# A change to a kernel

A Trainium2 kernel in raw Bass. Each change is traced through the code before it is run; then its result is given, and at the end why.

## The inputs

From the reference program:

~~~python
D_MODEL = 1024
BATCH = 1
SEQ = 512
DEPTH = 1
DEC_BATCH = 1
DEC_SEQ = 32
PAST_LEN = 128
CHUNK = 64
CONV_WIDTH = 31
D_CONV = D_MODEL
D_GMLP = D_MODEL
GMLP_CHUNK = 128
GMLP_GROUPS = 8
GMLP_GROUP_DIM = D_GMLP // GMLP_GROUPS
N_GROUPS = 4
EXPERTS_PER_GROUP = 8
N_EXPERTS = N_GROUPS * EXPERTS_PER_GROUP
TOP_K = 2
D_EXPERT = D_MODEL // 4
D_IN = 2 * D_CONV + 2 * D_GMLP + 2 * D_MODEL
EPS = 1e-6
kernel_name = "hybrid_conv_gmlp_hmoe_stream_step"
_drawn_inputs = setup_inputs
def setup_inputs(seed: int = 0) -> dict:
    key = jax.random.key(seed)
    ks = jax.random.split(key, 40)
    f32 = jnp.float32
    nrm = lambda k, shape, s: jax.random.normal(k, shape, f32) * s
    L = DEPTH
    return {
        "x_prompt": nrm(ks[0], (BATCH, SEQ, D_MODEL), 1.0),
        "x_sample": nrm(ks[1], (DEC_BATCH, DEC_SEQ, D_MODEL), 1.0),
        "cache_conv": nrm(ks[2], (L, DEC_BATCH, CONV_WIDTH - 1, D_CONV), 1.0),
        "c_prompt": nrm(ks[3], (BATCH, D_MODEL), 1.0),
        "c_sample": nrm(ks[4], (DEC_BATCH, D_MODEL), 1.0),
        "w_ada": nrm(ks[5], (L, D_MODEL, 6 * D_MODEL), 0.5 * D_MODEL ** -0.5),
        "b_ada": nrm(ks[6], (L, 6 * D_MODEL), 0.02),
        "g_norm1": 1.0 + nrm(ks[7], (L, D_MODEL), 0.02),
        "g_norm2": 1.0 + nrm(ks[8], (L, D_MODEL), 0.02),
        "w_in": nrm(ks[9], (L, D_MODEL, D_IN), D_MODEL ** -0.5),
        "b_in": nrm(ks[10], (L, D_IN), 0.02),
        "conv_w": nrm(ks[11], (L, CONV_WIDTH, D_CONV), CONV_WIDTH ** -0.5),
        "conv_b": nrm(ks[12], (L, D_CONV), 0.02),
        "ln_g": 1.0 + nrm(ks[13], (L, D_CONV), 0.02),
        "ln_b": nrm(ks[14], (L, D_CONV), 0.02),
        "w_a": nrm(ks[15], (L, D_CONV, D_MODEL), D_CONV ** -0.5),
        "v_ln_g": 1.0 + nrm(ks[16], (L, D_GMLP), 0.02),
        "v_ln_b": nrm(ks[17], (L, D_GMLP), 0.02),
        "w_s": nrm(ks[18], (L, GMLP_GROUPS, GMLP_CHUNK, GMLP_CHUNK), GMLP_CHUNK ** -0.5),
        "b_s": 1.0 + nrm(ks[19], (L, GMLP_GROUPS, GMLP_CHUNK), 0.1),
        "w_b": nrm(ks[20], (L, D_GMLP, D_MODEL), D_GMLP ** -0.5),
        "w_o": nrm(ks[21], (L, D_MODEL, D_MODEL), D_MODEL ** -0.5),
        "w_rg": nrm(ks[22], (L, D_MODEL, N_GROUPS), D_MODEL ** -0.5),
        "b_rg": nrm(ks[23], (L, N_GROUPS), 0.01),
        "w_re": nrm(ks[24], (L, D_MODEL, N_EXPERTS), D_MODEL ** -0.5),
        "b_re": nrm(ks[25], (L, N_EXPERTS), 0.01),
        "w_gate": nrm(ks[26], (L, N_EXPERTS, D_MODEL, D_EXPERT), D_MODEL ** -0.5),
        "w_up": nrm(ks[27], (L, N_EXPERTS, D_MODEL, D_EXPERT), D_MODEL ** -0.5),
        "w_down": nrm(ks[28], (L, N_EXPERTS, D_EXPERT, D_MODEL), D_EXPERT ** -0.5),
        "g_final": 1.0 + nrm(ks[29], (D_MODEL,), 0.02),
        "w_ada_f": nrm(ks[30], (D_MODEL, 2 * D_MODEL), 0.5 * D_MODEL ** -0.5),
        "b_ada_f": nrm(ks[31], (2 * D_MODEL,), 0.02),
    }
def setup_inputs(seed=0):
    import zlib
    import numpy as np
    out = dict(_drawn_inputs(seed))
    spreads = {}
    factors = {'g_norm2': 5.136,
     'b_in': 2.748,
     'conv_b': 8.0,
     'ln_g': 8.0,
     'ln_b': 8.0,
     'v_ln_g': 2.842,
     'v_ln_b': 2.873,
     'b_s': 4.05,
     'b_rg': 8.0,
     'b_re': 8.0,
     'g_final': 8.306,
     'b_ada_f': 2.812}
    for name, (base, spread) in spreads.items():
        noise = np.random.default_rng([zlib.crc32(name.encode()), seed]).standard_normal(out[name].shape)
        drawn = base * np.exp(spread * noise) if base else spread * noise
        out[name] = __import__('jax').numpy.asarray(drawn.astype(out[name].dtype))
    for name, factor in factors.items():
        out[name] = (out[name] * factor).astype(out[name].dtype)
    return out
~~~

## The kernel

This version passes the check below. Parts that the changes do not touch are left out, as marked.

~~~python
from contextlib import ExitStack
import numpy as np
import concourse.bass as bass
from concourse import mybir
F32 = mybir.dt.float32
F32R = mybir.dt.float32r
I32 = mybir.dt.int32
BF16 = mybir.dt.bfloat16
U32 = mybir.dt.uint32
ALU = mybir.AluOpType
ACT = mybir.ActivationFunctionType
AX = mybir.AxisListType.X
# ... lines 13 to 28 left out
NG, EPG, NE = 4, 8, 32
# ... lines 30 to 33 left out
NSTATIC, NWIDE = 4, 5
NDYN = NE - NSTATIC
NPAIR = (NDYN - NWIDE + 1) // 2
OWN = NSTATIC // 2 + NWIDE + NPAIR
# ... lines 38 to 41 left out
NLOG = NG + NE
# ... lines 43 to 49 left out
def build(nc, a, y_out, hist_p_out, hist_s_out, v_out):
    with ExitStack() as ctx:
# ... lines 52 to 56 left out
        def split_parts(name, at, *dims):
# ... lines 58 to 60 left out
            with ExitStack() as place:
                if at:
                    place.enter_context(nc.sbuf_tensor(f"{name}_before", [P, at], F32))
# ... lines 64 to 71 left out
        def halves_of(at, n):
            with ExitStack() as place:
                place.enter_context(nc.sbuf_tensor("b3_before", [P, at], F32))
                return place.enter_context(nc.sbuf_tensor("b3", [P, n], BF16))[:, :]
        b3 = halves_of(O_X + KT * T, D)
        arena = sb("arena", [P, ARENA])
# ... lines 78 to 99 left out
        before = view(O_U + 2560, P)
# ... lines 101 to 202 left out
        dve_step = sem("dve_step")
# ... lines 204 to 214 left out
        x1_ready, x1_sd, h2_ready, h2_ps, h2_copied = (sem(n) for n in ("x1_ready", "x1_sd", "h2_ready", "h2_ps", "h2_copied"))
        h2_stored = [sem("h2_stored0"), sem("h2_stored1")]
        log_ps, log_ready, e_ready, oh_ready, rank_ps, tab_ready, tab_ps = (sem(n) for n in ("log_ps", "log_ready", "e_ready", "oh_ready", "rank_ps", "tab_ready", "tab_ps"))
        routed = sem("routed")
        tokens_known = sem("tokens_known")
        own_tab, own_ps, owned = sem("own_tab"), sem("own_ps"), sem("owned")
        gu_full = [sem(f"gu_full{r}") for r in range(4)]
        wd_full = [sem(f"wd_full{r}") for r in range(4)]
        g_idx, s_idx = sem("g_idx"), sem("s_idx")
        gathered = [sem("gathered0"), sem("gathered1")]
        scattered = [sem("scattered0"), sem("scattered1")]
        t_ps, hg_ready, gu_done, sil_ready, he_ready, he_ps, het_ready, down_done = (sem(n) for n in ("t_ps", "hg_ready", "gu_done", "sil_ready", "he_ready", "he_ps", "het_ready", "down_done"))
        experts_done, weighed, f_sample = sem("experts_done"), sem("weighed"), sem("f_sample")
        g2_in, g2_scaled, g2_ready, y_dve = sem("g2_in"), sem("g2_scaled"), sem("g2_ready"), sem("y_dve")
        fin_in, pair_in = sem("fin_in"), [sem(f"pair_in{t}") for t in range(TT)]
        f_sum, f_sd, f_out, f_stored = (sem(n) for n in ("f_sum", "f_sd", "f_out", "f_stored"))
        OHs = sb("OHs", [P, TT, NE], BF16)
        iotaI = sb("iotaI", [P, SLOTS], I32)
        iota = sb("iota", [P, SLOTS])
        tokidI = sb("tokidI", [P, TT], I32)
        tokid = sb("tokid", [P, TT])
        valid = sb("valid", [P, TT])
        steps = sb("steps", [P, STEPS])
        lg = table(TT, NLOG)
        one_g = table(TT, NG)
        one_e = table(2, TT, EPG)
        lsel = table(2, TT, EPG)
        prod = table(2 * TT, NE)
        scr = table(TT, EPG)
        mx = table(4, TT)
        diffs = table(TT, NG + 1)
        exps = table(TT, NG + 1)
        vals = table(3, 2, TT)
        OH = table(2, TT, NE)
        rank = table(2, TT)
        cmp = table(NE, STEPS)
        cum = table(2, 2 * NE)
        outside = table(2, TT)
        ovs = table(2, TT)
        eid = table(2, TT)
        q8 = table(2 * TT, STEPS)
        rev = table(1, EPG)
        q = table(2, TT)
        tile = table(2, TT)
        off = table(2, TT)
        TOH = table(2 * TT, UNITS)
        FOH = table(2 * TT, CAP)
        R = table(2 * TT, 2 * 3 * TILES)
        un = table(TILES)
        key = table(1, NDYN)
        higher = table(NDYN, NDYN)
        place = table(8, NDYN)
        base = table(3, NE)
        owned_by = table(2, NE)
        revn = table(1, NE)
        own_col = table(2)
        is_wide = table(2, TT)
        assert at_w[0] <= ARENA
        NCONST = 14 + STEPS
        block = ctx.enter_context(nc.Block())
        def cnt(i, c, per=1, more=0):
            return c * per + more if i is None else i * per + (c * per + more)
        def col(i, c):
            return slice(c, c + 1) if i is None else ds(i + c, 1)
        def slot(t):
            return (t + 1) % 2
        def tiles(eng, first, last, step, peeled=0):
            peeled += (last + 1 - first - peeled) % 2
            for t in range(first, first + peeled):
                step(None, t, slot(t))
            first += peeled
            if first <= last:
                with eng.Fori(0, (last + 1 - first) // 2) as half:
                    i = half * 2
                    for m in range(2):
                        step(i, first + m, slot(first + m))
        def some_overflow(eng):
            eng.wait_ge(owned, 1)
            n = eng.value_load(owner[0:1, UNITS:UNITS + 1], min_val=0, max_val=OVER)
            return eng.If(n > 2 * (ALWAYS - OWN))
# ... lines 295 to 301 stand in the diff
        LOADS = len(last_use)
        def unit_of(n):
            t = min(t for t, ns in enumerate(in_tile) if n in ns)
            return 2 * (t - 1) + in_tile[t].index(n)
        def uses(n):
            return n // 4 + 1
        def later(t):
            return 2 if t % 2 == 1 else 0, -3 if t % 2 == 1 else -2
        def full(eng, n):
            eng.wait_ge(w_full[n % 2], 32 * (n // 2 - 1))
        U_A, U_V, U_U, U_G, U_YB, U_YA, U_O = 4, 12, 14, 18, 26, 30, 34
        Q_A, Q_U = 4, 12
        NGATE = 2 * KT
        NB, EARLY = 12, 3
        V_ORDER = [(0, 0), (1, 0), None, (2, 0), (3, 0), (0, 1), (1, 1), (2, 1), (3, 1)]
        V_BANK = [0, 1, 2, 4, 5, 0, 1, 2, 3]
        w_ada = a["w_ada"][0].rearrange("(k p) n -> p k n", p=P)
        w_adaf = a["w_ada_f"].rearrange("(k p) n -> p k n", p=P)
        w_in = a["w_in"][0].rearrange("(k p) n -> p k n", p=P)
        w_a = a["w_a"][0].rearrange("(k p) n -> p k n", p=P)
        w_b = a["w_b"][0].rearrange("(k p) n -> p k n", p=P)
        w_o = a["w_o"][0].rearrange("(k p) n -> p k n", p=P)
        w_gate = a["w_gate"][0].rearrange("e (p k) n -> e p (k n)", p=P)
        w_up = a["w_up"][0].rearrange("e (p k) n -> e p (k n)", p=P)
        w_down = a["w_down"][0].rearrange("e (k p) n -> e p k n", p=P)
        b_adaf = a["b_ada_f"].rearrange("(o n) -> o n", o=1)
        @block.sync
        def _(sp):
            for t in range(4):
                sp.dma_start(x[:, t, :], a["x_prompt"][0, t * P:(t + 1) * P, :]).then_inc(x_in[t], 16)
            sp.dma_start(x[0:NSAMPLE, 4, :], a["x_sample"][0]).then_inc(x_in[4], 16)
            for n in range(4):
                sp.dma_start(W1[n], w_ada[:, :, n * BLK:(n + 1) * BLK]).then_inc(ada1_in[n], 16)
            def half_load(n, src, col0):
                sp.wait_ge(w_used, n - 1)
                for m in range(2):
                    sp.dma_start(W[n % 2][:, 4 * m:4 * m + 4, :], src[:, 4 * m:4 * m + 4, col0:col0 + BLK]).then_inc(w_full[n % 2], 16)
            def unit_load(n, cols, src=w_in):
                sp.wait_ge(w_used, n - 1 if n >= U_A + 2 else n - 3)
                for m in range(2):
                    sp.dma_start(WP[n % 2][:, m], src[:, :, cols[m]:cols[m] + P]).then_inc(w_full[n % 2], 16)
            for n in range(KT):
                unit_load(U_A + n, (n * P, D + n * P))
            for n in range(2):
                half_load(U_V + n, w_in, 3 * D + n * BLK)
            for n in range(4):
                unit_load(U_U + n, [2 * D + (2 * n + m) * P for m in range(2)])
            for n in range(8):
                c0 = 5 * D if n < 4 else 4 * D
                unit_load(U_G + n, [c0 + (2 * (n % 4) + m) * P for m in range(2)])
            def branch_load(q):
                unit_load(U_YB + q, [(2 * (q % 4) + m) * P for m in range(2)], w_b if q < 4 else w_a)
            def mod_of(m):
                return (w_ada, a["b_ada"], (4 + m) * BLK) if m < 8 else (w_adaf, b_adaf, (m - 8) * BLK)
            def load_mod(m):
                src, bias, c0 = mod_of(m)
                sp.dma_start(AW[m % 2], src[:, :, c0:c0 + BLK]).then_inc(mod_in[m % 2], 16)
            def load_bias(m):
                src, bias, c0 = mod_of(m)
                sp.dma_start(brow[:, m % 2, :], bias[:, c0:c0 + BLK].to_broadcast([2, BLK])).then_inc(bias_in[m % 2], 16)
            def mod_vec(n, rows, s):
                return mod[s:s + 1, n * D:(n + 1) * D].to_broadcast([rows, D])
            branch_load(0)
            branch_load(1)
            sp.wait_ge(gated, KT)
            load_mod(0)
            sp.wait_ge(w_used, U_YB)
            load_mod(1)
            load_bias(0)
            load_bias(1)
            for j in range(NGATE):
                if j % 2 == 1 and j // 2 + 2 < 8:
                    branch_load(j // 2 + 2)
                if 3 <= j < 3 + NB - 2:
                    sp.wait_ge(mod_ps, j - 2)
                    load_mod(j - 1)
                if 4 <= j < 4 + NB:
                    m = j - 4
                    sp.wait_ge(mod_added, m + 1)
                    sp.dma_start(mod[:, (4 + m) * BLK:(5 + m) * BLK], mrow[:, m % 2, :]).then_inc(mod_stored[m % 2], 16)
# ... lines 382 to 417 left out
            def load_owned(at, r):
                at = slice(at, at + 1) if isinstance(at, int) else ds(at, 1)
                e = sp.value_load(owner[0:1, at], min_val=0, max_val=NE - 1)
# ... lines 421 to 453 left out
        def _(pe):
# ... lines 455 to 684 left out
            for t in range(TT):
                for s in range(t + 1):
                    pe.matmul(PS[:, 1, t * NE:(t + 1) * NE], beforeB[:, :] if s == t else onesB[:, :], OHs[:, s, :],
                              start=(s == 0), stop=(s == t))
            for s in range(TT):
                last = pe.matmul(PS[:, 1, TT * NE:(TT + 1) * NE], onesB[:, :], OHs[:, s, :], start=(s == 0), stop=(s == TT - 1))
# ... lines 691 to 782 left out
        def _(act):
# ... lines 784 to 830 left out
            act.dma_start(brb[:, NG:NLOG], a["b_re"].to_broadcast([P, NE])).then_inc(rt_in, 16)
# ... lines 832 to 962 left out
            def load_d(at, r):
                at = slice(at, at + 1) if isinstance(at, int) else ds(at, 1)
                e = act.value_load(owner[0:1, at], min_val=0, max_val=NE - 1)
# ... lines 966 to 1002 left out
        def _(dve):
            steps_done = [0]
            def then(ins):
                steps_done[0] += 1
                ins.then_inc(dve_step, 1)
                dve.wait_ge(dve_step, steps_done[0])
            def soon(ins):
                steps_done[0] += 1
                ins.then_inc(dve_step, 1)
# ... lines 1012 to 1021 left out
            soon(dve.tensor_reduce(pick[:, :], ident[:, :].rearrange("p (q c) -> p c q", c=NSAMPLE)[:, 0:2, :], AX, ALU.add))
# ... lines 1023 to 1053 left out
            for s in range(2):
                ins = dve.scalar_tensor_tensor(out=S1[:, s, :], in0=VT[:, COL_MOD + 2 * KT + s:COL_MOD + 4 * KT:2], scalar=1.0,
# ... lines 1056 to 1068 left out
            for r in range(3):
                dve.tensor_copy(b3[32 * r:32 * r + 1, :], rest).then_inc(bias_split, 1)
                if r < 2:
                    dve.wait_ge(bias_split, r + 1)
                    then(dve.tensor_copy(piece, b3[32 * r:32 * r + 1, :]))
                    then(dve.tensor_tensor(rest, rest, piece, ALU.subtract))
            def tile_of(buf, j, c0, n):
                return buf[:, ds(j, 1), c0:c0 + n].rearrange("p o t -> p (o t)")
            def low_u(n):
                for m in range(2):
                    dve.wait_ge(gw_high, 2 * n + m + 1)
                    dve.tensor_tensor(wL2[n % 2][:, m], WP[n % 2][:, m], wH2[n % 2][:, m], ALU.subtract).then_inc(u_split, 1)
            for i in range(0, KT, 2):
# ... lines 1082 to 1099 left out
                if i == 2:
                    dve.wait_ge(g_high, KT)
                    for j in range(KT):
                        dve.tensor_tensor(gL[:, j, :], hT[:, j, :], gH[:, j, :], ALU.subtract).then_inc(g_split, 1)
                if i == 4:
                    low_u(0)
            def add_tiles(src):
                dve.wait_ge(dve_step, steps_done[0])
                for j in range(1, KT):
                    ins = dve.tensor_tensor(rstdc[:, :], src[:, 0, :] if j == 1 else rstdc[:, :], src[:, j, :], ALU.add)
# ... lines 1110 to 1126 left out
            for t in (3, 4, 0, 1, 2):
                w = WIDTH[t]
                vt = v[0:w, t, :]
                ins = dve.tensor_scalar(vt, vt, mv[0:w, t, 0:1], vsd[0:w, t:t + 1], ALU.subtract, ALU.mult)
# ... lines 1131 to 1137 left out
            for j in range(KT):
                dve.tensor_tensor(two(cv[:, j, :]), two(cv[:, j, :]), PS[:, 6:8, 0:CH], ALU.subtract).then_inc(centred, 1)
# ... lines 1140 to 1160 left out
            def low_of(first, before, src, dst):
                for j in range(first, KT):
                    dve.wait_ge(y_high, before + j - first + 1)
                    dve.tensor_tensor(dst[:, j, 0:T], src[:, j, 0:T], yH[:, j, :], ALU.subtract).then_inc(y_split, 1)
# ... lines 1165 to 1180 left out
            def add_bias(m):
# ... lines 1182 to 1186 left out
                for q in range(4):
                    ins = dve.tensor_tensor(mrow[:, b, :], PS[NSAMPLE * q:NSAMPLE * q + 2, 4 + b, :], mrow[:, b, :] if q else brow[:, b, :], ALU.add)
# ... lines 1189 to 1194 left out
            for j in range(EARLY):
                dve.tensor_copy(yH[:, j, :], uT[:, j, :]).then_inc(y_copied, 1)
                dve.wait_ge(y_copied, j + 1)
                dve.tensor_tensor(uL[:, j, 0:T], uT[:, j, 0:T], yH[:, j, :], ALU.subtract).then_inc(y_split, 1)
# ... lines 1199 to 1224 left out
                dve.wait_ge(x1_ready, t + 1)
                dve.wait_ge(x1_sd, t + 1)
                then(dve.reciprocal(rs[0:w, t:t + 1], sd[0:w, t:t + 1]))
                if t >= 2:
                    dve.wait_ge(h2_ps, t - 1)
                    dve.wait_ge(h2_stored[t % 2], 16 * (t // 2))
                then(dve.scalar_tensor_tensor(out=h2[0:w, t % 2, :], in0=x[0:w, t, :], scalar=rs[0:w, t:t + 1], in1=a2b[s][0:w, :],
                                              op0=ALU.mult, op1=ALU.mult))
                if t == 0:
                    dve.wait_ge(mb2_in, 32)
                dve.tensor_tensor(h2[0:w, t % 2, :], h2[0:w, t % 2, :], sh2b[s][0:w, :], ALU.add).then_inc(h2_ready, 1)
            def wide(ap, *shape):
                return ap.to_broadcast(list(shape))
            def first_one(out, logits, n, best):
                then(dve.tensor_reduce(best, logits, AX, ALU.max))
                then(dve.tensor_tensor(scr[:, :, 0:n], logits, wide(best.unsqueeze(2), P, TT, n), ALU.is_equal))
                then(dve.tensor_tensor(scr[:, :, 0:n], scr[:, :, 0:n], wide(rev[:, 0:1, EPG - n:EPG], P, TT, n), ALU.mult))
                then(dve.tensor_reduce(mx[:, 3, :], scr[:, :, 0:n], AX, ALU.max))
                then(dve.tensor_tensor(out, scr[:, :, 0:n], wide(mx[:, 3, :].unsqueeze(2), P, TT, n), ALU.is_equal))
            soon(dve.tensor_scalar(rev[:, 0, :], iota[:, 0:EPG], -1.0, float(EPG), ALU.mult, ALU.add))
            for k in range(2):
                soon(dve.tensor_scalar(vals[:, 0, k, :], tokid[:, :], 1.0, None, ALU.add))
                soon(dve.tensor_scalar(vals[:, 1, k, :], tokid[:, :], 1.0, float(k * T + 1), ALU.mult, ALU.add))
                soon(dve.tensor_scalar(outside[:, k, :], valid[:, :], -float(UNITS), float(UNITS), ALU.mult, ALU.add))
            soon(dve.memset(cum, 0.0))
            soon(dve.tensor_scalar(revn[:, 0, :], iota[:, 0:NE], -1.0, float(NE - 1), ALU.mult, ALU.add))
            soon(dve.tensor_copy(base[:, 0, :], iota[:, 0:NE]))
            soon(dve.memset(base[:, 1, :], 0.0))
            soon(dve.tensor_scalar(own_col[:, 1:2], tokid[:, 0:1], -2.0 * OWN, None, ALU.add))
            then(dve.memset(lg, 0.0))
            dve.wait_ge(log_ps, 1)
            soon(dve.tensor_tensor(lg[:, 0:4, :], PS[:, 4, 0:4 * NLOG].rearrange("p (t n) -> p t n", n=NLOG),
                                   wide(brb[:, :].unsqueeze(1), P, 4, NLOG), ALU.add))
            then(dve.tensor_tensor(lg[0:NSAMPLE, 4, :], PS[0:NSAMPLE, 4, 4 * NLOG:5 * NLOG], brb[0:NSAMPLE, :], ALU.add))
            groups = lg[:, :, 0:NG]
            first_one(one_g, groups, NG, mx[:, 0, :])
            soon(dve.tensor_tensor(diffs[:, :, 0:NG], groups, wide(mx[:, 0, :].unsqueeze(2), P, TT, NG), ALU.subtract))
            picked = prod.rearrange("p (g t) e -> p g t e", g=2)
            for g in range(NG):
                one = wide(one_g[:, :, g:g + 1], P, TT, EPG)
                (then if g == NG - 1 else soon)(
                    dve.tensor_tensor(picked[:, 0, :, g * EPG:(g + 1) * EPG], lg[:, :, NG + g * EPG:NG + (g + 1) * EPG], one, ALU.mult))
            then(dve.tensor_tensor(picked[:, 1, :, 0:2 * EPG], picked[:, 0, :, 0:2 * EPG], picked[:, 0, :, 2 * EPG:NE], ALU.add))
            then(dve.tensor_tensor(lsel[:, 0], picked[:, 1, :, 0:EPG], picked[:, 1, :, EPG:2 * EPG], ALU.add))
            first_one(one_e[:, 0], lsel[:, 0], EPG, mx[:, 1, :])
            then(dve.scalar_tensor_tensor(out=lsel[:, 1], in0=one_e[:, 0], scalar=-3.0e38, in1=lsel[:, 0], op0=ALU.mult, op1=ALU.add))
            first_one(one_e[:, 1], lsel[:, 1], EPG, mx[:, 2, :])
            dve.tensor_tensor(diffs[:, :, NG], mx[:, 2, :], mx[:, 1, :], ALU.subtract).then_inc(log_ready, 1)
            then(dve.tensor_tensor(one_g, one_g, wide(valid[:, :].unsqueeze(2), P, TT, NG), ALU.mult))
            for g in range(NG):
                for k in range(2):
                    ins = dve.tensor_tensor(OH[:, k, :, g * EPG:(g + 1) * EPG], one_e[:, k], wide(one_g[:, :, g:g + 1], P, TT, EPG), ALU.mult)
                    (then if (g, k) == (NG - 1, 1) else soon)(ins)
            dve.tensor_tensor(OHs[:, :, :], OH[:, 0], OH[:, 1], ALU.add).then_inc(oh_ready, 1)
            pair_oh = OH.rearrange("p k t e -> p (k t) e")
            flat = {n: ap.rearrange("p a b -> p (a b)") for n, ap in
                    (("rank", rank), ("ovs", ovs), ("eid", eid), ("q", q), ("tile", tile), ("off", off), ("outside", outside), ("is_wide", is_wide))}
            def dot(out, with_e):
                then(dve.tensor_tensor(prod, pair_oh, wide(with_e.unsqueeze(1), P, 2 * TT, NE), ALU.mult))
                then(dve.tensor_reduce(out, prod, AX, ALU.add))
            dve.wait_ge(e_ready, 1)
            then(dve.tensor_reduce(mx[:, 0, :], exps[:, :, 0:NG], AX, ALU.add))
            then(dve.scalar_tensor_tensor(out=mx[:, 0, :], in0=exps[:, :, NG], scalar=1.0, in1=mx[:, 0, :], op0=ALU.add, op1=ALU.mult))
            then(dve.reciprocal(vals[:, 2, 0, :], mx[:, 0, :]))
            soon(dve.tensor_tensor(vals[:, 2, 1, :], vals[:, 2, 0, :], exps[:, :, NG], ALU.mult))
            dve.wait_ge(rank_ps, 1)
            earlier = PS[:, 1, 0:TT * NE].rearrange("p (t e) -> p t e", e=NE)
            for k in range(2):
                soon(dve.tensor_tensor(prod[:, k * TT:(k + 1) * TT, :], OH[:, k], earlier, ALU.mult))
            then(dve.tensor_tensor(cmp, wide(PS[:, 1, TT * NE:(TT + 1) * NE].unsqueeze(2), P, NE, STEPS),
                                   wide(steps[:, :].unsqueeze(1), P, NE, STEPS), ALU.is_gt))
            soon(dve.scalar_tensor_tensor(out=key[:, 0, :], in0=PS[:, 1, TT * NE + NSTATIC:(TT + 1) * NE], scalar=float(NE), in1=revn[:, 0, NSTATIC:NE],
                                          op0=ALU.mult, op1=ALU.add))
            soon(dve.tensor_reduce(cum[:, 0, NE:2 * NE], cmp, AX, ALU.add))
            then(dve.tensor_reduce(flat["rank"], prod, AX, ALU.add))
            then(dve.tensor_tensor(higher, wide(key[:, 0:1, :], P, NDYN, NDYN), wide(key[:, 0, :].unsqueeze(2), P, NDYN, NDYN), ALU.is_gt))
            rnk, right, alone, j, low, both, add, first = (place[:, n, :] for n in range(8))
            then(dve.tensor_reduce(j, higher, AX, ALU.add))
            soon(dve.tensor_scalar(first, j, 1.0, None, ALU.is_lt))
            then(dve.scalar_tensor_tensor(out=rnk, in0=j, scalar=float(NWIDE), in1=j, op0=ALU.is_ge, op1=ALU.add))
# ... lines 1305 to 1318 stand in the diff
            while step < NE:
                then(dve.tensor_tensor(cum[:, 1 - at, NE:2 * NE], cum[:, at, NE:2 * NE], cum[:, at, NE - step:2 * NE - step], ALU.add))
                at, step = 1 - at, 2 * step
            upto, before_it = cum[:, at, NE:2 * NE], cum[:, at, NE - 1:2 * NE - 1]
            soon(dve.scalar_tensor_tensor(out=owned_by[:, 0, :], in0=base[:, 1, :], scalar=-64.0, in1=base[:, 0, :], op0=ALU.mult, op1=ALU.add))
            then(dve.scalar_tensor_tensor(out=base[:, 2, :], in0=before_it, scalar=2.0 * OWN - 1.0, in1=base[:, 1, :], op0=ALU.add, op1=ALU.subtract))
            then(dve.scalar_tensor_tensor(out=owned_by[:, 0, :], in0=owned_by[:, 0, :], scalar=tokid[:, 0:1], in1=iota[:, 0:NE], op0=ALU.is_equal, op1=ALU.mult))
            then(dve.scalar_tensor_tensor(out=owned_by[:, 1, :], in0=upto, scalar=own_col[:, 1:2], in1=owned_by[:, 0, :], op0=ALU.is_le, op1=ALU.add))
            soon(dve.tensor_reduce(own_col[:, 0:1], owned_by[:, 1, :], AX, ALU.add))
            dot(flat["ovs"], base[:, 2, :])
            dve.sem_inc(own_tab)
            soon(dve.tensor_scalar(flat["off"], flat["eid"], 128.0, None, ALU.is_ge))
            then(dve.tensor_tensor(q8, wide(flat["rank"].unsqueeze(2), P, 2 * TT, STEPS), wide(steps[:, :].unsqueeze(1), P, 2 * TT, STEPS), ALU.is_ge))
            then(dve.scalar_tensor_tensor(out=flat["is_wide"], in0=flat["eid"], scalar=64.0, in1=flat["off"], op0=ALU.is_ge, op1=ALU.add))
            soon(dve.scalar_tensor_tensor(out=flat["eid"], in0=flat["is_wide"], scalar=-64.0, in1=flat["eid"], op0=ALU.mult, op1=ALU.add))
            then(dve.tensor_reduce(flat["q"], q8, AX, ALU.add))
            soon(dve.scalar_tensor_tensor(out=flat["off"], in0=flat["q"], scalar=-float(CAP), in1=flat["rank"], op0=ALU.mult, op1=ALU.add))
            soon(dve.tensor_tensor(flat["ovs"], flat["ovs"], flat["eid"], ALU.subtract))
            then(dve.tensor_tensor(flat["is_wide"], flat["q"], flat["is_wide"], ALU.is_gt))
            soon(dve.tensor_tensor(flat["eid"], flat["eid"], flat["outside"], ALU.add))
            then(dve.tensor_tensor(flat["ovs"], flat["ovs"], flat["is_wide"], ALU.mult))
            then(dve.tensor_tensor(flat["eid"], flat["eid"], flat["q"], ALU.add))
            then(dve.tensor_tensor(flat["tile"], flat["eid"], flat["ovs"], ALU.add))
            soon(dve.tensor_tensor(FOH, wide(flat["off"].unsqueeze(2), P, 2 * TT, CAP), wide(iota[:, 0:CAP].unsqueeze(1), P, 2 * TT, CAP), ALU.is_equal))
            then(dve.tensor_tensor(TOH, wide(flat["tile"].unsqueeze(2), P, 2 * TT, UNITS), wide(iota[:, 0:UNITS].unsqueeze(1), P, 2 * TT, UNITS), ALU.is_equal))
            def rows_of_table(n):
                what = vals[:, n].rearrange("p k t -> p (k t)")
                for h in range(2):
                    at = (3 * h + n) * TILES
                    ins = dve.tensor_tensor(R[:, :, at:at + TILES], TOH[:, :, h::2], wide(what.unsqueeze(2), P, 2 * TT, TILES), ALU.mult)
                    if h == 0 or n == 1:
                        soon(ins)
                    else:
                        ins.then_inc(tab_ready, 1)
            rows_of_table(0)
            rows_of_table(1)
            rows_of_table(2)
            soon(dve.tensor_copy(owner[0:1, UNITS:UNITS + 1], upto[0:1, NE - 1:NE]))
            dve.wait_ge(tab_ps, 1)
            then(dve.tensor_scalar(un[0:SLOTS, :], PS[0:SLOTS, 2, 0:TILES], 0.0, 4096.0, ALU.is_equal, ALU.mult))
            dve.scalar_tensor_tensor(out=tokI[:, :], in0=PS[0:SLOTS, 2, 0:TILES], scalar=-1.0, in1=un[0:SLOTS, :],
                                     op0=ALU.add, op1=ALU.add).then_inc(tokens_known, 1)
            dve.wait_ge(tab_ps, 2)
            then(dve.tensor_copy(wsel[:, 0, :], PS[0:SLOTS, 6, TILES:2 * TILES]))
            then(dve.scalar_tensor_tensor(out=wsel[:, 1, :], in0=PS[0:SLOTS, 2, 0:TILES], scalar=float(NPROMPT + 1), in1=wsel[:, 0, :],
                                          op0=ALU.is_ge, op1=ALU.mult))
            soon(dve.tensor_tensor(wsel[:, 0, :], wsel[:, 0, :], wsel[:, 1, :], ALU.subtract))
            dve.wait_ge(tokens_known, 1)
            dve.scalar_tensor_tensor(out=pairI[:, :], in0=PS[0:SLOTS, 6, 0:TILES], scalar=-1.0, in1=un[0:SLOTS, :],
                                     op0=ALU.add, op1=ALU.add).then_inc(routed, 1)
            dve.wait_ge(routed, 1)
            dve.wait_ge(own_ps, 1)
            then(dve.tensor_scalar(owner[0:1, 0:UNITS], PS[0:1, 3, 0:UNITS], float(NE - 1), None, ALU.min))
            dve.sem_inc(owned)
            def take_rows(i, t, b):
                dve.wait_ge(t_ps, cnt(i, t))
                dve.tensor_copy(hG[:, b, 512:1024], PS[:, 1, :]).then_inc(hg_ready, 1)
            def gate_hidden(i, t):
                dve.wait_ge(sil_ready, cnt(i, t))
                dve.tensor_tensor(he, PS[:, 2, DE:2 * DE], sil, ALU.mult).then_inc(he_ready, 1)
            def take_hidden(i, t):
                dve.wait_ge(he_ps, cnt(i, t))
                dve.tensor_copy(heT.rearrange("p k s -> p (k s)"), PS[:, 3, 0:2 * SLOTS]).then_inc(het_ready, 1)
            def select_g2(i, t, b):
                dve.wait_ge(g2_scaled, cnt(i, t))
                dve.scalar_tensor_tensor(out=gsel[b], in0=g2b[1], scalar=wsel[:, 1, col(i, t - 1)], in1=gsel[b],
                                         op0=ALU.mult, op1=ALU.add).then_inc(g2_ready, 1)
            def weigh(i, t, b):
                dve.wait_ge(g2_ready, cnt(i, t))
                dve.wait_ge(down_done, cnt(i, t))
                if t >= 3:
                    dve.wait_ge(scattered[b], cnt(i, t, 8, -8 * (1 + b)))
                dve.tensor_tensor(Y[:, b, :], PS[:, 4 + 2 * b:6 + 2 * b, :].rearrange("p h n -> p (h n)"), gsel[b], ALU.mult).then_inc(y_dve, 1)
            def expert_tile(i, t, b):
                gate_hidden(i, t)
                take_rows(i, t + 1, 1 - b)
                weigh(i, t - 1, 1 - b)
                take_hidden(i, t)
                select_g2(i, t, b)
            def expert_tiles(first, last, peeled):
# ... lines 1399 to 1434 left out
        def _(pool):
# ... lines 1436 to 1440 left out
            pool.affine_select(out=ident[:, :], in_=ident[:, :], compare_op=ALU.not_equal, fill=1.0, base=0,
                               pattern=[[-1, P]], channel_multiplier=1).then_inc(consts, 1)
            pool.affine_select(out=before, in_=before, compare_op=ALU.is_gt, fill=0.0, base=0,
                               pattern=[[1, P]], channel_multiplier=-1).then_inc(consts, 1)
            pool.affine_select(out=valid[:, :], in_=valid[:, :], compare_op=ALU.is_gt, fill=0.0, base=T,
                               pattern=[[-P, TT]], channel_multiplier=-1).then_inc(consts, 1)
            pool.iota(iotaI[:, :], pattern=[[1, SLOTS]], base=0, channel_multiplier=0).then_inc(consts, 1)
            pool.iota(tokidI[:, :], pattern=[[P, TT]], base=0, channel_multiplier=1).then_inc(consts, 1)
# ... lines 1449 to 1453 left out
            for m in range(STEPS):
                pool.memset(steps[:, m:m + 1], float(CAP * (m + 1))).then_inc(consts, 1)
            pool.memset(aF[:, :, 0:HIST], 0.0).then_inc(aF_written, 4)
            pool.wait_ge(ws_in, 16)
            for h in range(KT):
                pool.affine_select(out=wsR[:, h, :], in_=wsR[:, h, :], compare_op=ALU.is_ge, fill=0.0, base=0,
                                   pattern=[[-1, P]], channel_multiplier=1).then_inc(ws_masked, 1)
            def low_gate(q):
                for m in range(2):
                    pool.wait_ge(gw_high, KT + 2 * q + m + 1)
                    pool.tensor_tensor(wL2[q % 2][:, m], WP[q % 2][:, m], wH2[q % 2][:, m], ALU.subtract).then_inc(gw_split, 1)
# ... lines 1465 to 1543 left out
~~~

## The check

Each version is built for the chip and then run in the instruction-level simulator with its race detector on. The run must end, and the outputs must be finite and agree with the reference within bounds. A version can fail by a data race, a semaphore race, a deadlock, NaN or inf, wrong values, a read of memory that it has not written, or a refusal by the build. The simulator fills memory that was never written with NaN and refuses most reads of bytes that still belong to an earlier tile.

## Change 1, to the kernel above

~~~diff
--- before.py
+++ after.py
@@ -295,7 +295,7 @@
         in_tile = [[]]
         for t in range(1, ALWAYS + 1):
             first = in_tile[-1][-1] + 1 if t > 1 else 0
-            alone = 2 < t <= 2 + 2 * NWIDE and t % 2 == 1
+            alone = t in (3, 7, 10, 13, 16)
             again = t == 4
             in_tile.append([first] if alone else [first - again, first + 1 - again])
         last_use = {n: t for t, ns in enumerate(in_tile) for n in ns}
@@ -1305,14 +1305,21 @@
             soon(dve.tensor_scalar(right, rnk, float(NWIDE + NPAIR), None, ALU.is_ge))
             then(dve.tensor_scalar(alone, rnk, float(NWIDE), None, ALU.is_lt))
             soon(dve.tensor_tensor(base[:, 1, NSTATIC:NE], alone, first, ALU.add))
-            soon(dve.scalar_tensor_tensor(out=add, in0=alone, scalar=float(4 * NWIDE - 2), in1=right, op0=ALU.mult, op1=ALU.add))
             then(dve.scalar_tensor_tensor(out=j, in0=right, scalar=-float(NPAIR), in1=rnk, op0=ALU.mult, op1=ALU.add))
-            then(dve.tensor_scalar(low, j, 4.0, -float(4 * NWIDE - 6), ALU.mult, ALU.add))
-            soon(dve.tensor_tensor(cum[:, 0, NE:2 * NE], cum[:, 0, NE:2 * NE], base[:, 1, :], ALU.subtract))
-            then(dve.tensor_scalar(both, j, 2.0, 4.0, ALU.mult, ALU.add))
-            soon(dve.tensor_scalar(cum[:, 0, NE:2 * NE], cum[:, 0, NE:2 * NE], 0.0, None, ALU.max))
-            soon(dve.scalar_tensor_tensor(out=add, in0=base[:, 1, NSTATIC:NE], scalar=64.0, in1=add, op0=ALU.mult, op1=ALU.add))
-            then(dve.tensor_tensor(both, both, low, ALU.min))
+            soon(dve.scalar_tensor_tensor(out=add, in0=base[:, 1, NSTATIC:NE], scalar=64.0, in1=right, op0=ALU.mult, op1=ALU.add))
+            soon(dve.tensor_scalar(low, j, 4.0, 10.0, ALU.mult, ALU.add))
+            soon(dve.tensor_scalar(both, j, 2.0, 6.0 - 2 * NWIDE, ALU.mult, ALU.add))
+            soon(dve.tensor_scalar(rnk, j, float(NWIDE + 3), None, ALU.is_ge))
+            then(dve.tensor_tensor(cum[:, 0, NE:2 * NE], cum[:, 0, NE:2 * NE], base[:, 1, :], ALU.subtract))
+            soon(dve.scalar_tensor_tensor(out=add, in0=first, scalar=-2.0, in1=add, op0=ALU.mult, op1=ALU.add))
+            soon(dve.tensor_tensor(low, low, alone, ALU.mult))
+            soon(dve.scalar_tensor_tensor(out=rnk, in0=j, scalar=float(NWIDE + 7), in1=rnk, op0=ALU.is_ge, op1=ALU.add))
+            soon(dve.tensor_scalar(right, j, float(NWIDE + 5), None, ALU.is_ge))
+            then(dve.tensor_scalar(cum[:, 0, NE:2 * NE], cum[:, 0, NE:2 * NE], 0.0, None, ALU.max))
+            soon(dve.tensor_tensor(add, add, low, ALU.add))
+            then(dve.scalar_tensor_tensor(out=right, in0=j, scalar=float(NWIDE + 9), in1=right, op0=ALU.is_ge, op1=ALU.add))
+            then(dve.tensor_tensor(rnk, rnk, right, ALU.add))
+            then(dve.scalar_tensor_tensor(out=both, in0=rnk, scalar=2.0, in1=both, op0=ALU.mult, op1=ALU.add))
             then(dve.tensor_tensor(base[:, 0, NSTATIC:NE], both, add, ALU.add))
             dot(flat["eid"], base[:, 0, :])
             at, step = 0, 1
~~~

### Trace

1. Hunks in order.
 - Hunk 1: `alone` in the `in_tile` builder goes from odd t in 3..12 to `t in (3, 7, 10, 13, 16)`. It touches `in_tile`, `last_use`, `LOADS` and `unit_of`, hence which weight load n (ring slot n % 4) each tile uses.
 - Hunk 2: the DVE arithmetic for `base[:, 0, NSTATIC:NE]` is rewritten. It touches rows of `place` (rnk, right, alone, j, low, both, add, first), `base` and `cum`, all in SBUF. Only `dve_step` is involved; no PSUM bank, tag or shape changes.

2. Constants: NE=32, NSTATIC=4, NWIDE=5, NDYN=28, NPAIR=(28-5+1)//2=12, OWN=2+5+12=19, so 38 owned units. The formula must name the same units as the builder.

3. Hunk 1 by hand.
 - t=1 [0,1], t=2 [2,3], t=3 [4], t=4 (`again`) [4,5], t=5 [6,7], t=6 [8,9], t=7 [10].
 - t=8 [11,12], t=9 [13,14], t=10 [15], t=11 [16,17], t=12 [18,19], t=13 [20].
 - t=14 [21,22], t=15 [23,24], t=16 [25], t=17 [26,27], t=18 [28,29], t=19 [30,31].
 The old list also reached [26,27] at t=17 and [30,31] at t=19, so `LOADS` is unchanged for any ALWAYS of 19 or more. The value of ALWAYS is left out.

4. Units from `unit_of(n)` = 2*(t-1)+index. The alone tiles 3, 7, 10, 13, 16 own units 4, 12, 18, 24, 30. Load 4 takes t=3 as the minimum, hence unit 4; load 5 gives 2*3+1=7. The pair tiles start at 6 (only 7 free), 8, 10, 14, 16, 20, 22, 26, 28, 32, 34, 36: twelve tiles holding 23 experts.

5. Ranks entering hunk 2. `higher` gives j=0..27. `rnk = (j>=5)+j` gives 0..4 and 6..28. `right` is rnk>=17, `alone` is rnk<5, `first` is j<1. The new j is rnk-12*right: 0..4 for wide, 6..16 for left, 5..16 for right. So (5, left) is never produced, which leaves unit 6 for the first expert.

6. New formula: base0 = 2j-4 + 2*rnk' + right + 64*base1 - 2*first + alone*(4j+10). Here rnk' counts the thresholds 8, 12, 10 and 14 that j reaches.
 - Without the 64s, j=0: -4-2+10=4. j=1: -2+14=12. j=2: 0+18=18. j=3: 2+22=24. j=4: 4+26=30.
 - j=5 right: 6+1=7. j=6: 8/9. j=7: 10/11. j=8: 12+2=14. j=9: 16. j=10: 16+4=20. j=11: 22.
 - j=12: 20+6=26. j=13: 28. j=14: 24+8=32. j=15: 34. j=16: 36/37.
 Every value equals the list of step 4, with no collision and no gap.

7. Do the 64 flags still decode? `base[:, 1]` is 2 for the first expert, 1 for the other wide ones, 0 elsewhere. eid is 132 for the first, at most 64+30=94 for the wide ones and at most 37 for the rest. `is_ge 128` plus `is_ge 64` yields 2, 1, 0, and `scalar=-64.0` strips the flags. `owned_by` subtracts 64*base1 likewise, so units 4, 12, 18, 24, 30 find their experts. Units 5, 6 and 13 match nobody, but no load n asks for them. For a unit below 38, `own_col` is negative, and `upto` cannot be at or below that because of the max with 0.

8. Overflow tile: `before_it + 37 - base1`, plus q when q exceeds `is_wide`. For a wide expert other than the first, q=2 gives before_it+38, the first overflow unit. `cum` still has base1 subtracted and is then clamped. Not altered in value.

9. Same-engine hazards, since the Trainium skill's VectorE page says a DRAIN does not make a same-engine read-after-write safe. Each `then` waits for the full count of `dve_step`, covering all earlier `soon`s.
 - `base[:, 1]` (soon) is written before `then(... out=j ...)`, and `add` reads it after that. `alone` ends in its own `then`, which also covers `right`.
 - Group A (add, low, both, rnk) reads j, right and base1, all waited for. It overwrites rnk, whose last reader was the waited j. No member reads another's output. `then(cum - base1)` closes the group.
 - Group B: `add` from first and add; `low` from low and alone; `rnk` from j and rnk; `right` from j. All inputs come from group A or earlier, and the old right was read by add in group A. `then(cum max 0)` reads the `cum` that its preceding `then` completed.
 - Group C: `add + low` (soon) beside `then(right += j>=14)`: disjoint outputs, inputs complete.
 - `then(rnk + right)`, `then(both += 2*rnk)` and `then(base0 = both + add)` are each waited for before the next.

10. Does `cum` arrive earlier or later for anyone? Its `tensor_reduce` is a `soon` several `then`s earlier. The scan `while step < NE` starts after `dot(flat["eid"], ...)`, itself made of `then`s. Ordered.

11. Are `right`, `rnk` or `j` wanted with their old meaning afterwards? The printed lines after the hunk use `flat`, `base`, `cum`, `upto` and `before_it`, and none of these rows. Nothing stale is read.

12. Legality: the operands are fp32 SBUF rows of `place`, `base` and `cum` on the same partitions, [P, 28] or [P, 32] each. `scalar_tensor_tensor` with is_ge/add, mult/add and `tensor_scalar` with mult/add already occur in the kernel with the same kinds of operand. `6.0 - 2 * NWIDE` is the float -4.0. The values are integers below 256, exact in fp32. No space changes.

13. Ring of four weight slots: n % 4 with `uses(n)` = n//4+1 depends on n only. Reuse of slot n%4 follows n-4. Tile 16 needs only load 25, and tile 17 needs 26 and 27, whose predecessors 22 and 23 were last used at 14 and 15. At most two loads are live in a tile, so no cycle arises from the ring itself. The lines that wait on `last_use` are left out.

14. `later(t)` encodes a regular pattern: slot 2 for odd t, 0 for even, uses (t-3)/2 or (t-2)/2. At t=20, n=32 gives slot 0, count 9=(20-2)/2, which agrees. At t=17, n=26 gives slot 2, count 7, which agrees. Under the old table the pattern already held from t=12 (n=16, slot 0, count 5); now it holds only from 17. Would a loop starting between 12 and 16 break? The loop bounds are in omitted lines. The table is built up to ALWAYS, at least 19 by the `ALWAYS - OWN` test, which suggests that `later` serves tiles beyond it. The question stays open on unseen lines.

15. Weighing: the builder's units and the DVE formula agree for all 28 ranks, the flags decode, and every dependent DVE pair has a wait. The riskiest new access is the reuse of `right` and `rnk` as threshold counters; `then(dve.tensor_tensor(cum..., base[:, 1, :], ALU.subtract))` closes it, ordering their old readers before the overwrite. The residual risk is an unseen loop relying on the former alternation. The forecast is a pass.

Verdict before the run: it passes the check (chance of passing: 86 in 100).

### Result

The version passed the check.

## Why change 1 passed

A near version failed with a data race:

~~~text
RaceCondition: Single-core race (core 0)
READ(arena) without proper synchronization with prior op WRITE(arena) which is DVE instruction #588, but this READ is only synchronized with DVE instructions through #587.
Prior Instruction I-7597 : DVE TensorTensor wait:S[dve_step]>=157 out=[dt.float32@arena_set+39710:[[40912, 128], [1, 28]]] in=[dt.float32@arena_set+39506:[[40912, 128], [1, 28]], dt.float32@arena_set+39646:[[40912, 128], [1, 28]]] op=AluOpType.add  update:S[dve_step]++1
[cut]
~~~

From that version to this one:

~~~diff
--- before.py
+++ after.py
@@ -1306,19 +1306,19 @@
             then(dve.tensor_scalar(alone, rnk, float(NWIDE), None, ALU.is_lt))
             soon(dve.tensor_tensor(base[:, 1, NSTATIC:NE], alone, first, ALU.add))
+            then(dve.scalar_tensor_tensor(out=j, in0=right, scalar=-float(NPAIR), in1=rnk, op0=ALU.mult, op1=ALU.add))
             soon(dve.scalar_tensor_tensor(out=add, in0=base[:, 1, NSTATIC:NE], scalar=64.0, in1=right, op0=ALU.mult, op1=ALU.add))
-            then(dve.scalar_tensor_tensor(out=j, in0=right, scalar=-float(NPAIR), in1=rnk, op0=ALU.mult, op1=ALU.add))
-            soon(dve.scalar_tensor_tensor(out=add, in0=first, scalar=-2.0, in1=add, op0=ALU.mult, op1=ALU.add))
             soon(dve.tensor_scalar(low, j, 4.0, 10.0, ALU.mult, ALU.add))
             soon(dve.tensor_scalar(both, j, 2.0, 6.0 - 2 * NWIDE, ALU.mult, ALU.add))
             soon(dve.tensor_scalar(rnk, j, float(NWIDE + 3), None, ALU.is_ge))
-            then(dve.tensor_scalar(first, j, float(NWIDE + 5), None, ALU.is_ge))
+            then(dve.tensor_tensor(cum[:, 0, NE:2 * NE], cum[:, 0, NE:2 * NE], base[:, 1, :], ALU.subtract))
+            soon(dve.scalar_tensor_tensor(out=add, in0=first, scalar=-2.0, in1=add, op0=ALU.mult, op1=ALU.add))
             soon(dve.tensor_tensor(low, low, alone, ALU.mult))
             soon(dve.scalar_tensor_tensor(out=rnk, in0=j, scalar=float(NWIDE + 7), in1=rnk, op0=ALU.is_ge, op1=ALU.add))
-            soon(dve.scalar_tensor_tensor(out=first, in0=j, scalar=float(NWIDE + 9), in1=first, op0=ALU.is_ge, op1=ALU.add))
-            then(dve.tensor_tensor(cum[:, 0, NE:2 * NE], cum[:, 0, NE:2 * NE], base[:, 1, :], ALU.subtract))
-            soon(dve.tensor_scalar(cum[:, 0, NE:2 * NE], cum[:, 0, NE:2 * NE], 0.0, None, ALU.max))
+            soon(dve.tensor_scalar(right, j, float(NWIDE + 5), None, ALU.is_ge))
+            then(dve.tensor_scalar(cum[:, 0, NE:2 * NE], cum[:, 0, NE:2 * NE], 0.0, None, ALU.max))
             soon(dve.tensor_tensor(add, add, low, ALU.add))
-            then(dve.tensor_tensor(first, first, rnk, ALU.add))
-            then(dve.scalar_tensor_tensor(out=both, in0=first, scalar=2.0, in1=both, op0=ALU.mult, op1=ALU.add))
+            then(dve.scalar_tensor_tensor(out=right, in0=j, scalar=float(NWIDE + 9), in1=right, op0=ALU.is_ge, op1=ALU.add))
+            then(dve.tensor_tensor(rnk, rnk, right, ALU.add))
+            then(dve.scalar_tensor_tensor(out=both, in0=rnk, scalar=2.0, in1=both, op0=ALU.mult, op1=ALU.add))
             then(dve.tensor_tensor(base[:, 0, NSTATIC:NE], both, add, ALU.add))
             dot(flat["eid"], base[:, 0, :])
~~~

The easiest place to break was the read of `base[:, 1, NSTATIC:NE]`. `soon(dve.tensor_tensor(base[:, 1, NSTATIC:NE], alone, first, ALU.add))` writes it without a wait. The rule decides the case: the Trainium skill's VectorE page says the DRAIN makes no same-engine read-after-write safe. In this kernel a `then` supplies the missing wait, because it waits for every `dve_step` counted so far. Here `then(... out=j, in0=right ...)` stands between that write and `add`, which reads it with `scalar=64.0`.

In the near version `add` came directly after the write, and the `then` on `j` followed both. The message names a write of 28 floats at 39710, from inputs at 39506 and 39646. The inputs lie 140 = 5*28 apart, which fits `place` rows 2 (`alone`) and 7 (`first`). After row 7 `base` would begin at 39674, so 39710 is row 1, column 4. The later read is not printed; it is likely the adjacent `add`, since only the write, #588, was uncovered and #587 was covered.

The remaining new dependencies also have a `then` between them. The new numbers match `in_tile`: wide experts get units 4, 12, 18, 24, 30, and the other 23 get unit 7 and the pair tiles from 8 to 37.

On a chip. No chip run of this version is shown, and a pass in the simulator leaves that open.

The trace in hindsight. The forecast was right. Step 9 decided it, in its first item: `base[:, 1]` is written before `then(... out=j ...)` and `add` reads it afterwards. Step 15 is false in one detail: the `then` on `cum` closes the reuse of `right` only, because `soon(dve.tensor_scalar(rnk, j, ...))` overwrites `rnk` before it. The old readers of `rnk` are ordered by the earlier `then` on `j`, as step 9 says. Step 15 also ranked the reuse of `right` and `rnk` as riskiest, while the near run failed at the `base[:, 1]` read that step 9 had already closed. Steps 13 and 14 rested partly on left-out lines, the waits on `last_use` and the loop bounds that use `later(t)`. The pass settles the doubt of step 14 for the simulated run only.

To carry over. When DVE instructions written with `soon` and `then` are regrouped, check for each input that a full wait stands between its last writer and the read. A `then` placed one line after the reader does not protect it.
